# RWKV chunk operands: `front` and `back` merged into one `operands` stage built from PSUM accumulation, with a new phase plan and new buffer choices

A Trainium2 kernel in Tile, reviewed for correctness before it was run.

## The reference

~~~python
import jax, jax.numpy as jnp
from jax import lax
import numpy as np
D_MODEL = 1024
BATCH = 1
SEQ = 512
DEPTH = 2
N_MIXERS = 2
CHUNK = 64
RMS_EPS = 1e-6
RWKV_HEAD = 64
RWKV_HEADS = D_MODEL // RWKV_HEAD
DECAY_LORA = max(32, int(round(1.8 * D_MODEL ** 0.5 / 32)) * 32)
A_LORA = max(32, int(round(1.8 * D_MODEL ** 0.5 / 32)) * 32)
GATE_LORA = max(32, int(round(0.6 * D_MODEL ** 0.8 / 32)) * 32)
GN_EPS = 64e-5
N_SHIFT_MIX = 6
SGU_BLOCK = 128
D_SGU = D_MODEL
SGU_GROUPS = 8
SGU_GROUP_DIM = D_SGU // SGU_GROUPS
LN_EPS = 1e-5
D_FF = -(-8 * D_MODEL // (3 * 256)) * 256
N_A = (DEPTH + 1) // N_MIXERS + (0 if N_MIXERS == 2 else 0)
N_B = DEPTH // N_MIXERS
kernel_name = "rwkv7_sgu_interleaved_sandwich_trunk"
def _rmsnorm(x, g):
    x32 = x.astype(jnp.float32)
    y = x32 * lax.rsqrt(jnp.mean(x32 * x32, axis=-1, keepdims=True) + RMS_EPS)
    return (y * g.astype(jnp.float32)).astype(x.dtype)
def _token_shift(x):
    return jnp.pad(x[:, :-1], ((0, 0), (1, 0), (0, 0)))
def _rwkv7_scan(r, w, k, v, a, b):
    B, T, H, N = r.shape
    def step(S, inp):
        r_t, w_t, k_t, v_t, a_t, b_t = inp
        sa = jnp.einsum('bhij,bhj->bhi', S, a_t)
        S = (S * w_t[:, :, None, :]
             + sa[..., None] * b_t[:, :, None, :]
             + v_t[..., None] * k_t[:, :, None, :])
        y = jnp.einsum('bhij,bhj->bhi', S, r_t)
        return S, y
    xs = tuple(jnp.moveaxis(t, 1, 0) for t in (r, w, k, v, a, b))
    S0 = jnp.zeros((B, H, N, N), jnp.float32)
    _, y = lax.scan(step, S0, xs)
    return jnp.moveaxis(y, 0, 1)
def _rwkv7_time_mix(x, mix, w_rkv, w0, w1, w2, a0, a1, a2, g1, g2,
                    k_k, k_a, r_k, gn_w, gn_b, w_o):
    B, T, D = x.shape
    H, N = RWKV_HEADS, RWKV_HEAD
    f32 = jnp.float32
    xx = _token_shift(x) - x
    xs = x[None] + xx[None] * mix[:, None, None, :]
    r, k, v = jnp.einsum('cbtd,cde->cbte', xs[:3], w_rkv)
    xw, xa, xg = xs[3], xs[4], xs[5]
    w_raw = (w0 + jnp.tanh(xw @ w1) @ w2).astype(f32)
    w_log = -jax.nn.softplus(-w_raw) - 0.5
    decay = jnp.exp(-jnp.exp(w_log))
    a = jax.nn.sigmoid(a0 + (xa @ a1) @ a2)
    g = jax.nn.sigmoid(xg @ g1) @ g2
    heads = lambda t: t.reshape(B, T, H, N).astype(f32)
    kk = heads(k * k_k)
    kk = kk / jnp.maximum(jnp.sqrt(jnp.sum(kk * kk, axis=-1, keepdims=True)), 1e-12)
    k = k * (1.0 + (a - 1.0) * k_a)
    r_h, k_h, v_h, a_h = heads(r), heads(k), heads(v), heads(a)
    y = _rwkv7_scan(r_h, decay.reshape(B, T, H, N), k_h, v_h, -kk, kk * a_h)
    mu = jnp.mean(y, axis=-1, keepdims=True)
    var = jnp.mean(jnp.square(y - mu), axis=-1, keepdims=True)
    y = (y - mu) * lax.rsqrt(var + GN_EPS)
    y = y * gn_w.reshape(H, N).astype(f32) + gn_b.reshape(H, N).astype(f32)
    y = y + jnp.sum(r_h * k_h * r_k.astype(f32), axis=-1, keepdims=True) * v_h
    y = y.reshape(B, T, D).astype(x.dtype)
    return (y * g) @ w_o
def _sgu_mixer(x, w_in, b_in, ln_w, ln_b, ws, bs, w_out):
    B, T, D = x.shape
    h = jax.nn.gelu(x @ w_in + b_in, approximate=False)
    u, v = jnp.split(h, 2, axis=-1)
    v32 = v.astype(jnp.float32)
    mu = jnp.mean(v32, axis=-1, keepdims=True)
    var = jnp.mean(jnp.square(v32 - mu), axis=-1, keepdims=True)
    v = ((v32 - mu) * lax.rsqrt(var + LN_EPS) * ln_w.astype(jnp.float32)
         + ln_b.astype(jnp.float32)).astype(x.dtype)
    n_blk = T // SGU_BLOCK
    vb = v.reshape(B, n_blk, SGU_BLOCK, SGU_GROUPS, SGU_GROUP_DIM)
    chunk_id = jnp.arange(SGU_BLOCK) // CHUNK
    mask = chunk_id[None, :] <= chunk_id[:, None]
    ws_m = jnp.where(mask[None], ws, jnp.zeros((), ws.dtype))
    s = jnp.einsum('gij,bnjgc->bnigc', ws_m, vb) + bs.T[None, None, :, :, None]
    s = s.reshape(B, T, D_SGU)
    return (u * s) @ w_out
def _swiglu(x, w_gate, w_up, w_down):
    return (jax.nn.silu(x @ w_gate) * (x @ w_up)) @ w_down
def setup_inputs(seed: int = 0) -> dict:
    key = jax.random.key(seed)
    ks = jax.random.split(key, 32)
    D = D_MODEL
    nrm = lambda k, shape, scale: jax.random.normal(k, shape, jnp.float32) * scale
    return {
        "x": nrm(ks[0], (BATCH, SEQ, D), 1.0),
        "norm_gains": 1.0 + nrm(ks[1], (DEPTH, 4, D), 0.1),
        "rwkv_mix": jax.random.uniform(ks[2], (N_A, N_SHIFT_MIX, D), jnp.float32),
        "rwkv_w_rkv": nrm(ks[3], (N_A, 3, D, D), D ** -0.5),
        "rwkv_w0": jax.random.uniform(ks[4], (N_A, D), jnp.float32, -6.5, -1.5),
        "rwkv_w1": nrm(ks[5], (N_A, D, DECAY_LORA), D ** -0.5),
        "rwkv_w2": nrm(ks[6], (N_A, DECAY_LORA, D), 0.5 * DECAY_LORA ** -0.5),
        "rwkv_a0": nrm(ks[7], (N_A, D), 0.1),
        "rwkv_a1": nrm(ks[8], (N_A, D, A_LORA), D ** -0.5),
        "rwkv_a2": nrm(ks[9], (N_A, A_LORA, D), 0.5 * A_LORA ** -0.5),
        "rwkv_g1": nrm(ks[10], (N_A, D, GATE_LORA), D ** -0.5),
        "rwkv_g2": nrm(ks[11], (N_A, GATE_LORA, D), GATE_LORA ** -0.5),
        "rwkv_k_k": 0.85 + nrm(ks[12], (N_A, D), 0.05),
        "rwkv_k_a": 1.0 + nrm(ks[13], (N_A, D), 0.05),
        "rwkv_r_k": -0.04 + nrm(ks[14], (N_A, RWKV_HEADS, RWKV_HEAD), 0.02),
        "rwkv_gn_w": 1.0 + nrm(ks[15], (N_A, D), 0.1),
        "rwkv_gn_b": nrm(ks[16], (N_A, D), 0.02),
        "rwkv_w_o": nrm(ks[17], (N_A, D, D), D ** -0.5),
        "sgu_w_in": nrm(ks[18], (N_B, D, 2 * D_SGU), D ** -0.5),
        "sgu_b_in": nrm(ks[19], (N_B, 2 * D_SGU), 0.02),
        "sgu_ln_w": 1.0 + nrm(ks[20], (N_B, D_SGU), 0.1),
        "sgu_ln_b": nrm(ks[21], (N_B, D_SGU), 0.02),
        "sgu_ws": nrm(ks[22], (N_B, SGU_GROUPS, SGU_BLOCK, SGU_BLOCK), SGU_BLOCK ** -0.5),
        "sgu_bs": 1.0 + nrm(ks[23], (N_B, SGU_GROUPS, SGU_BLOCK), 0.1),
        "sgu_w_out": nrm(ks[24], (N_B, D_SGU, D), D_SGU ** -0.5),
        "ffn_w_gate": nrm(ks[25], (DEPTH, D, D_FF), D ** -0.5),
        "ffn_w_up": nrm(ks[26], (DEPTH, D, D_FF), D ** -0.5),
        "ffn_w_down": nrm(ks[27], (DEPTH, D_FF, D), D_FF ** -0.5),
    }
def reference(x, norm_gains,
              rwkv_mix, rwkv_w_rkv, rwkv_w0, rwkv_w1, rwkv_w2, rwkv_a0, rwkv_a1, rwkv_a2,
              rwkv_g1, rwkv_g2, rwkv_k_k, rwkv_k_a, rwkv_r_k, rwkv_gn_w, rwkv_gn_b, rwkv_w_o,
              sgu_w_in, sgu_b_in, sgu_ln_w, sgu_ln_b, sgu_ws, sgu_bs, sgu_w_out,
              ffn_w_gate, ffn_w_up, ffn_w_down):
    for i in range(DEPTH):
        j = i // N_MIXERS
        h = _rmsnorm(x, norm_gains[i, 0])
        if i % N_MIXERS == 0:
            h = _rwkv7_time_mix(h, rwkv_mix[j], rwkv_w_rkv[j], rwkv_w0[j], rwkv_w1[j],
                                rwkv_w2[j], rwkv_a0[j], rwkv_a1[j], rwkv_a2[j], rwkv_g1[j],
                                rwkv_g2[j], rwkv_k_k[j], rwkv_k_a[j], rwkv_r_k[j],
                                rwkv_gn_w[j], rwkv_gn_b[j], rwkv_w_o[j])
        else:
            h = _sgu_mixer(h, sgu_w_in[j], sgu_b_in[j], sgu_ln_w[j], sgu_ln_b[j],
                           sgu_ws[j], sgu_bs[j], sgu_w_out[j])
        x = x + _rmsnorm(h, norm_gains[i, 1])
        h = _rmsnorm(x, norm_gains[i, 2])
        h = _swiglu(h, ffn_w_gate[i], ffn_w_up[i], ffn_w_down[i])
        x = x + _rmsnorm(h, norm_gains[i, 3])
    return x
_drawn_inputs = setup_inputs
def setup_inputs(seed=0):
    import zlib
    import numpy as np
    out = dict(_drawn_inputs(seed))
    spreads = {}
    factors = {'rwkv_w1': 3.001,
     'rwkv_w2': 2.974,
     'rwkv_gn_b': 2.967,
     'sgu_b_in': 4.129,
     'sgu_ln_b': 7.808}
    for name, (base, spread) in spreads.items():
        noise = np.random.default_rng([zlib.crc32(name.encode()), seed]).standard_normal(out[name].shape)
        drawn = base * np.exp(spread * noise) if base else spread * noise
        out[name] = __import__('jax').numpy.asarray(drawn.astype(out[name].dtype))
    for name, factor in factors.items():
        out[name] = (out[name] * factor).astype(out[name].dtype)
    return out
~~~

## The kernel before

This version passed the check below.

Parts that the change does not touch are left out, as marked.

~~~python
from contextlib import ExitStack
import concourse.bass as bass
import concourse.tile as tile
from concourse import mybir
from concourse.masks import make_identity
F32 = mybir.dt.float32
F32R = mybir.dt.float32r
I32 = mybir.dt.int32
AF = mybir.ActivationFunctionType
ALU = mybir.AluOpType
P = 128
T = 512
D = 1024
KT = D // P
TT = T // P
H2 = 8
C = 64
NC = T // C
DFF = 2816
NJ = DFF // P
RMS_EPS = 1e-6
GN_EPS = 64e-5
LN_EPS = 1e-5
LN_HALF = -0.6931471805599453
BANKS_RWKV = dict(pa=(0,), pl=(1, 2), pt=(3, 4), pb=(5, 6), pe=(0, 7, 3, 4), us=(0,), yp=(7,), mp=(5,), pf=(6,),
                  h0=(1, 3, 5, 7), h1=(2, 4, 0, 6), tr=(1, 2))
BANKS = dict(pa=(3, 4, 0, 7), pb=(1, 2, 5, 6), h0=(1, 2, 5, 6), h1=(3, 4, 0, 7), tr=(1, 2, 5, 6))
SLOTS = 17
E2 = 7
PLAN = "P0 E0 P1 P2 E1 P3 I0 E2 E3 X0 F0 B0 V0 F1 V1 B1 S0 I1 F2 V2 S1 B2 N0 V3 F3 N1 S2 B3 N2 S3 N3".split()
XV = "xxxeeees"
XSLOTS = 13
LAG = 2
DECAY = 0.5 * 0.6065306597126334
class Norm:
    def __init__(self, trunk, col):
        self.k, self.col = trunk, col
        self.hT, self.xts, self.y = [], [], []
    def step(self, tt, xt):
# ... lines 40 to 45 left out
        for srcs in k.rows_T(xt, lambda n: k.bank("tr", n)):
            for kt, src in srcs:
                nc.scalar.activation(self.hT[kt][:, 0, tok], src, AF.Copy, scale=gain(kt))
            for kt, src in srcs:
                nc.vector.scalar_tensor_tensor(self.hT[kt][:, 1, tok], src, gain(kt), self.hT[kt][:, 0, tok].bitcast(F32),
                                               op0=ALU.mult, op1=ALU.subtract)
    def finish(self):
        k = self.k
        junk = k.sm.tile([P, D], F32, name="hn", tag="hn", bufs=2)
        for xt in self.xts:
            s = [k.sumsq(xt[:, c:c + 512], junk[:, c:c + 512]) for c in (0, 512)]
            y = k.sm.tile([P, 1], F32, name="y2", tag="y2", bufs=8)
            self.y.append(k.rsqrt1(s[1], k.part(s[0], 1.0 / D, RMS_EPS), 1.0 / D, y))
    def row(self):
        k, nc = self.k, self.k.nc
        t = k.sm.tile([P, D], F32, name="hn", tag="hn", bufs=2)
        yb, dg = t[:, 0:T], t[:, T:2 * T]
        pt = k.bank("tr", "yb")
        for tt in range(TT):
            nc.gpsimd.tensor_scalar(dg[:, tt * P:(tt + 1) * P], k.ident, self.y[tt][:, 0:1], None, op0=ALU.mult)
        nc.tensor.matmul(pt, k.ones, dg, start=True, stop=True)
        nc.scalar.copy(yb, pt)
        return yb
class Trunk:
    def __init__(self, ctx, tc, ins, out):
# ... lines 71 to 75 left out
        self.const = ep(tc.tile_pool(name="const", bufs=1))
        self.wp = ep(tc.tile_pool(name="wp", bufs=2))
        self.xp = ep(tc.tile_pool(name="xp", bufs=TT))
        self.f0p = ep(tc.tile_pool(name="f0p", bufs=2))
        self.gp = ep(tc.tile_pool(name="gp", bufs=2))
        self.sm = ep(tc.tile_pool(name="sm", bufs=4))
        self.sp = ep(tc.tile_pool(name="sp", bufs=1))
        self.wx, self.nw = None, 0
        self.side = nc.vector
        self.ps = ep(tc.tile_pool(name="ps", bufs=1, space=bass.MemoryType.PSUM))
        self.tags, self.turn = BANKS_RWKV, {}
        self.ident = self.const.tile([P, P], F32, name="ident")
        make_identity(nc, self.ident)
        self.ones = self.const.tile([P, P], F32, name="ones")
        nc.gpsimd.memset(self.ones, 1.0)
        nc.scalar.activation(self.small("rr"), self.ones[:, 0:1], AF.Sqrt)
    def bank(self, tag, name):
# ... lines 93 to 95 left out
        return self.ps.tile([P, 512], F32, name=name, tag=f"b{use[n % len(use)]}", bufs=1)
# ... lines 97 to 102 left out
    def slot(self, shape, dt, name, tag="s"):
        if tag == "x":
            return self.sx.tile(shape, dt, name=name, tag="x", bufs=XSLOTS)
        return self.sp.tile(shape, dt, name=name, tag="s", bufs=SLOTS)
    def split(self, hi, lo, src):
        self.nc.scalar.copy(hi, src)
        self.nc.vector.tensor_tensor(lo, src, hi.bitcast(F32), op=ALU.subtract)
    def weight(self, src, pool=False, spare=None):
        nc = self.nc
        shape = [P] + list(src.shape[1:])
        raw = self.wp.tile(shape, F32, name="wraw", tag="wraw", bufs=2)
# ... lines 114 to 118 left out
        else:
            hi = wp.tile(shape, F32R, name="whi", tag="whi", bufs=2)
            lo = wp.tile(shape, F32R, name="wlo", tag="wlo", bufs=2)
# ... lines 122 to 132 left out
    def rsqrt(self, ss, n, scale, eps):
        nc, sm = self.nc, self.sm
        v = nc.vector
        a = sm.tile([P, n], F32, name="nr_a", tag="nr_a")
        v.tensor_scalar(a, ss, scale, eps, op0=ALU.mult, op1=ALU.add)
        h = sm.tile([P, n], I32, name="nr_h", tag="nr_h")
        v.tensor_scalar(h, a.bitcast(I32), 1, None, op0=ALU.arith_shift_right)
        y = sm.tile([P, n], F32, name="nr_y", tag="nr_y")
        v.tensor_scalar(y.bitcast(I32), h, -1.0, float(0x5F3759DF), op0=ALU.mult, op1=ALU.add)
        t = sm.tile([P, n], F32, name="nr_t", tag="nr_t")
# ... lines 143 to 147 left out
    def bcast_row(self, row):
        t = self.gp.tile([P, D], F32, name="gain", tag="gain", bufs=2)
        self.nc.gpsimd.dma_start(out=t, in_=row.partition_broadcast(P))
        return t
    def small(self, name):
        return self.sm.tile([P, 1], F32, name=name, tag=name, bufs=6 if name in ("rc", "rh") else 4)
    def sumsq(self, src, junk):
        s = self.small("ss")
        self.nc.scalar.activation(junk, src, AF.Square, accum_out=s)
# ... lines 157 to 187 left out
    def out_proj(self, acts, wrows, nk, row, xts, store=None, tail=3, norm=None, spare=None):
# ... lines 189 to 209 left out
        def post0(tt, junk):
            acc = accs[0][tt]
            s = self.sumsq(acc, junk)
            if tt % 2 == 0:
                f0.append(self.f0p.tile([P, 2, 512], F32, name="f0", tag="f0", bufs=2))
# ... lines 215 to 229 left out
        hn_tile = lambda: self.sm.tile([P, D], F32, name="hn", tag="hn", bufs=2)
# ... lines 231 to 250 left out
    def ffn(self, li, xts, norm, store=None, nxt=None):
# ... lines 252 to 264 left out
        for j in range(NJ):
# ... lines 266 to 275 left out
            sg = self.fp.tile([P, T], F32, name="sg", tag="sg", bufs=1)
# ... lines 277 to 285 left out
    def load_features(self):
# ... lines 287 to 294 left out
        for n, group in enumerate(groups):
            size = sum(cnt for _, _, cnt in group)
            rows = self.slot([P, D], F32, "frows")[0:size, 0:P]
            vecT = self.const.tile([P, size], F32, name=f"vecT{n}")
# ... lines 299 to 306 left out
        def turn(n):
            vecT, rows, size = turns[n]
            pt = self.bank("pl", "vt")
            nc.tensor.transpose(pt[:, 0:size], rows, self.ident[0:size, 0:size])
            nc.vector.tensor_copy(vecT, pt[:, 0:size])
        turn(0)
        self.features = lambda: turn(1)
    def rwkv(self, x0, nxt):
        nc, i, tc = self.nc, self.i, self.tc
        v, a, g = nc.vector, nc.scalar, nc.gpsimd
        mm = nc.tensor.matmul
        with ExitStack() as ctx:
            ep = ctx.enter_context
            rp = ep(tc.tile_pool(name="rp", bufs=1))
            dp = ep(tc.tile_pool(name="dp", bufs=1, space=bass.MemoryType.DRAM))
            Vd = dp.tile([T, D], F32, name="Vd")
            sa = [dp.tile([P, 2, NC, 2, C], F32, name="sa") for _ in range(4)]
            sb = [dp.tile([P, 2, NC, 2, C], F32, name="sb") for _ in range(4)]
            od = dp.tile([KT, P, T], F32, name="od")
            Td = [dp.tile([P, 16, C], F32, name="Td") for _ in range(4)]
            def e(name, shape=(P, T), dt=F32):
                return rp.tile(list(shape), dt, name=name, tag="e", bufs=2)
            def el(name, shape=(P, T), dt=F32):
                return rp.tile(list(shape), dt, name=name, tag="el", bufs=2)
            def e2(name, shape=(P, 2, T), dt=F32):
                return rp.tile(list(shape), dt, name=name, tag="e2", bufs=E2)
            def s4(name, shape, dt=F32):
                return self.slot(shape, dt, name)
            def xslot(name, shape, dt=F32):
                return self.xp.tile(shape, dt, name=name, tag="x", bufs=TT)
            def gslot(name, shape):
                return self.gp.tile(shape, F32, name=name, tag="gain", bufs=2)
            mk2 = rp.tile([P, 2, C], F32, name="mk2")
            g.memset(mk2, 1.0)
            for r in (0, 64):
                for j, op in ((0, ALU.is_gt), (1, ALU.is_ge)):
                    g.affine_select(out=mk2[r:r + 64, j, :], in_=mk2[r:r + 64, j, :], compare_op=op,
                                    fill=0.0, base=0, pattern=[[1, C]], channel_multiplier=-1)
            rmask = rp.tile([P, NC, C], mybir.dt.bfloat16, name="rmask")
            g.memset(rmask, 1.0)
            g.memset(rmask[:, :, 0:1], 0.0)
            bones = rp.tile([P, P], F32, name="bones")
            g.memset(bones, 0.0)
            g.memset(bones[0:64, 0:64], 1.0)
            g.memset(bones[64:128, 64:128], 1.0)
            lnh = rp.tile([P, 1], F32, name="lnh")
            g.memset(lnh, LN_HALF)
            hsel = rp.tile([P, 2], F32, name="hsel")
# ... lines 355 to 357 left out
            id32 = rp.tile([P, 32], F32, name="id32")
            g.memset(id32, 0.0)
            for r in range(0, P, 32):
                a.copy(id32[r:r + 32], self.ident[r:r + 32, r:r + 32])
            LA = rp.tile([P, 2, 2, NC, 32], F32, name="LA")
            LB = rp.tile([P, 2, 2, NC, 32], F32, name="LB")
            f16 = rp.tile([P, 1], F32, name="f16")
            for r in range(0, P, 32):
                a.copy(f16[r:r + 32], mk2[r:r + 32, 0, (16 if r % 64 == 0 else 48):][:, 0:1])
            w1 = s4("w1", [P, KT, 2, 64])
            nc.sync.dma_start(out=w1[:, :, 0], in_=i["rwkv_w1"][0].rearrange("(kt p) n -> p kt n", p=P))
            nc.sync.dma_start(out=w1[:, :, 1], in_=i["rwkv_a1"][0].rearrange("(kt p) n -> p kt n", p=P))
            h = [s4("h", [P, 2, 513]) for _ in range(4)]
            for t in h:
                g.memset(t[:, :, 0:1], 0.0)
            for tt in range(TT):
                hn = e2("hn", (P, D))
                s = [self.sumsq(x0[tt][:, c:c + 512], hn[:, c:c + 512]) for c in (0, 512)]
                y = self.rsqrt1(s[1], self.part(s[0], 1.0 / D, RMS_EPS), 1.0 / D)
# ... lines 377 to 379 left out
                for q, srcs in enumerate(self.rows_T(hn, lambda n: self.bank("pe", n))):
                    for kt, src in srcs:
                        dst = h[kt // 2][:, kt % 2, 1 + tt * P:1 + (tt + 1) * P]
                        gn = self.vec["g00"][:, kt:kt + 1]
                        if q:
                            a.activation(dst, src, AF.Copy, scale=gn)
                        else:
                            v.tensor_scalar(dst, src, gn, None, op0=ALU.mult)
            self.features()
            halfb = rp.tile([P, 2, KT], F32, name="halfb")
            v.tensor_scalar(halfb[:, 0, :], self.vec["rwkv_w0"], 0.5, None, op0=ALU.mult)
            v.tensor_scalar(halfb[:, 1, :], self.vec["rwkv_a0"], -0.5, None, op0=ALU.mult)
            hka = rp.tile([P, 2, KT], F32, name="hka")
            v.tensor_scalar(hka[:, 0, :], self.vec["rwkv_k_a"], -1.0, None, op0=ALU.mult)
            v.tensor_scalar(hka[:, 1, :], self.vec["rwkv_k_a"], -1.0, 2.0, op0=ALU.mult, op1=ALU.add)
            nkk = rp.tile([P, KT], F32, name="nkk")
# ... lines 396 to 398 left out
            omix = rp.tile([P, 48], F32, name="omix")
# ... lines 400 to 440 left out
            hid = rp.tile([P, 2, T], F32R, name="hid", tag="hid", bufs=1)
# ... lines 442 to 456 left out
            sg = rp.tile([P, 2, T], F32R, name="sg")
            sgb = rp.tile([96, T], F32R, name="sgb")
# ... lines 459 to 506 left out
            def small_split(name, src_fn, b):
                raw = rp.tile([P, 2 * P], F32, name=name, tag="ss_raw", bufs=1)
                src_fn(raw, slice(b * 2 * P, (b + 1) * 2 * P))
                hi = rp.tile([P, 2 * P], F32R, name=name + "h", tag="ss_hi", bufs=2)
                lo = rp.tile([P, 2 * P], F32R, name=name + "l", tag="ss_lo", bufs=2)
# ... lines 512 to 521 left out
            def early(b, k, r):
                with tc.high_priority():
                    wh, wl = small_split("wa2", load_wa2, b)
                    pc = rp.tile([P, 2, NC], F32, name="pc", tag="pc", bufs=4)
                    pr = lambda q: 2 * b + q
                    fcs = lambda q: slice(q * P, (q + 1) * P)
                    tw, ta = (self.f0p.tile([P, 2, T], F32, name=n, tag="f0", bufs=2) for n in ("tw", "ta"))
# ... lines 529 to 560 left out
                    kk = k
                    for q in q2:
                        v.scalar_tensor_tensor(kk[:, q, :], k[:, q, :], nkk[:, pr(q):pr(q) + 1], ri[:, q, :], op0=ALU.mult, op1=ALU.mult)
                    sv = lambda t: flat(t).rearrange("p (c t) -> p c t", t=C)
# ... lines 565 to 567 left out
                    v.tensor_tensor(flat(kk), flat(kk), flat(Pi), op=ALU.mult)
                    for q in q2:
                        ll = self.bank("pe", "ll")
                        for c in range(NC):
                            for hd in range(2):
                                mm(ll[head[hd], c * C:(c + 1) * C], kk[head[hd], q, c * C:(c + 1) * C], ma[head[hd], q, c * C:(c + 1) * C],
                                   start=True, stop=True)
                        lv = ll.rearrange("p (c t) -> p c t", t=C)
                        for z in (0, 64):
                            a.copy(LA[z:z + 32, b % 2, q], lv[z:z + 32, :, 0:32])
                            a.copy(LB[z:z + 32, b % 2, q], lv[z:z + 32, :, 32:64])
                            a.copy(LA[z + 32:z + 64, b % 2, q], lv[z + 32:z + 64, :, 32:64])
                    bps = self.bank("pe", "bps")
                    for q in q2:
                        v.scalar_tensor_tensor(ta[:, q, :], r[:, q, :], fv("rwkv_r_k", pr(q)), kp[:, q, :], op0=ALU.mult, op1=ALU.mult)
                        for c in range(NC):
                            tt, par = c // 2, c % 2
                            mm(bps[par * 64:par * 64 + 64, (tt * 2 + q) * 2:(tt * 2 + q) * 2 + 2], ta[:, q, c * C:(c + 1) * C],
                               hsel, start=True, stop=True)
                    BN = rp.tile([P, TT, 2, 2], F32, name="bn", tag="bn", bufs=4)
                    v.tensor_copy(BN.rearrange("p t q h -> p (t q h)"), bps[:, 0:16])
                    v.tensor_tensor(sv(r), sv(r), Ppf[:, :, 1:C + 1], op=ALU.mult)
                    v.tensor_tensor(flat(kp), flat(kp), flat(Pi), op=ALU.mult)
                    for n, t in enumerate((ma, r)):
                        nc.sync.dma_start(out=sa[b][:, :, :, n, :].rearrange("p q c t -> p (q c) t"), in_=sv(t))
                    for hd in range(2):
                        for n, t in ((hd, kk), (1 - hd, kp)):
                            nc.sync.dma_start(out=sb[b][head[hd], :, :, n, :].rearrange("p q c t -> p (q c) t"), in_=sv(t)[head[hd]])
                    return dict(pc=pc, BN=BN)
            def front(b, o):
                MV, ST, BX = {}, {}, {}
                for hh in range(2):
                    st = ST[hh] = e2("ST", (P, 2, 4, 2, C))
                    nc.sync.dma_start(out=st.rearrange("p q c n t -> p q (c n t)"),
                                      in_=sb[b][:, :, 4 * hh:4 * hh + 4].rearrange("p q c n t -> p q (c n t)"))
                    for q in q2:
                        mv = MV[hh, q] = s4("MV", [P, 4, 2, 2, C])
                        for hd in range(2):
                            g.memset(mv[head[1 - hd], :, :, hd], 0.0)
                            nc.sync.dma_start(out=mv[head[hd], :, :, hd].rearrange("p c n t -> p (c n) t"),
                                              in_=sa[b][head[hd], q, 4 * hh:4 * hh + 4].rearrange("p c n t -> p (c n) t"))
                for hh, q in units:
                    st, mv = ST[hh][:, q], MV[hh, q]
                    bx = BX[hh, q] = s4("BX", [P, 4, 4, C])
                    for hd in range(2):
                        g.tensor_copy(bx[head[hd], 2 + hd], self.ident[head[hd], head[hd]].unsqueeze(1).broadcast_to([64, 4, C]))
                    for hd in range(2):
                        rows, other = head[hd], head[1 - hd]
                        lm = self.bank("pl", "lm")
                        for cc in range(4):
                            mm(lm[:, cc * P:(cc + 1) * P], st[:, cc].rearrange("p n t -> p (n t)"), mv[:, cc, :, hd, :], start=True, stop=True)
                        lv = lm.rearrange("p (c a t) -> p c a t", c=4, a=2)
                        v.tensor_tensor(mv[other, :, :, hd], lv[other],
                                        mk2[other].unsqueeze(1).broadcast_to([64, 4, 2, C]), op=ALU.mult)
                        a.copy(bx[rows, 1], lv[rows, :, 1, :])
                    v.tensor_tensor(bx[:, 1], bx[:, 1], mk2[:, 1:2, :].broadcast_to([P, 4, C]), op=ALU.mult)
                    sf = st.rearrange("p c n t -> p c (n t)")
                    pt = self.bank("pl", "bkt")
                    for cc in range(4):
                        nc.tensor.transpose(pt[:, cc * P:(cc + 1) * P], sf[:, cc], self.ident)
                    pv = pt.rearrange("p (c h f) -> p c h f", c=4, h=2)
                    for hd in range(2):
                        rows, other = head[hd], head[1 - hd]
                        a.copy(bx[rows, 0], pv[rows, :, hd])
                        a.copy(bx[other, 2 + hd], pv[other, :, hd])
                o.update(MV=MV, BX=BX)
            def inverses(n):
                Dm = self.sm.tile([P, 2, 528], F32, name="hn", tag="hn", bufs=2)
                g.memset(full(Dm), 0.0)
                g.memset(Dm.rearrange("p b r -> p (b r)")[:, 0:1024:33], 1.0)
                LX = e2("LX", (P, 2, 528))
                LAu, LBu = (t.rearrange("p b q c t -> p (b q c) t") for t in (LA, LB))
# ... lines 640 to 643 left out
                for j in range(15):
                    m = 15 - j
                    tm = rp.tile([P, 2, 64], F32, name="tm", tag="tm", bufs=1)
                    tv = tm[:, :, 0:m * (j + 1)].rearrange("p b (i c) -> p b i c", c=j + 1)
                    v.tensor_tensor(tv, LXd[:, :, j + 1:16, j:j + 1].broadcast_to([P, 2, m, j + 1]),
                                    Dmd[:, :, j:j + 1, 0:j + 1].broadcast_to([P, 2, m, j + 1]), op=ALU.mult)
                    v.tensor_tensor(Dmd[:, :, j + 1:16, 0:j + 1], Dmd[:, :, j + 1:16, 0:j + 1], tv, op=ALU.add)
                Dn = self.sm.tile([P, 32, 32], F32, name="hn", tag="hn", bufs=2)
                Dt = e2("Dt", (P, 32, 32))
                v.transpose(Dn.rearrange("p u s -> p s u"), full(Dm).rearrange("p t s -> p s t"))
                v.transpose(Dt.rearrange("p u t -> p t u"), full(Dm))
                for b in (0, 1):
                    merge(2 * n + b, *(t[:, 16 * b:16 * b + 16] for t in (LAu, LBu, Dn, Dt)))
            def merge(b, LAu, LBu, Dn, Dt):
                Tt = s4("Tt", [P, 16, C])
                for z in (32, 96):
                    g.memset(Tt[z:z + 32, :, 0:32], 0.0)
                quarters = [(64 * hd + 32 * x, hd, x) for hd in q2 for x in q2]
                Qp = self.bank("pt", "Qp")
                for u in range(16):
                    for z, hd, x in quarters:
                        mm(Qp[z:z + 32, u * 32:(u + 1) * 32], LAu[z:z + 32, u, :], Dn[z:z + 32, u, :], start=True, stop=True)
                Qs = el("Qs", (P, 16, 32))
                v.tensor_tensor(Qs, Qp.rearrange("p (u s) -> p u s", s=32), id32.unsqueeze(1).broadcast_to([P, 16, 32]), op=ALU.add)
                Np = self.bank("pt", "Np")
                Tp = self.bank("pt", "Tp")
                for u in range(16):
                    for z in (0, 64):
                        mm(Np[z:z + 32, u * 32:(u + 1) * 32], Dt[z:z + 32, u, :], Qs[z:z + 32, u, :], start=True, stop=True)
                for u in range(16):
                    for z, hd, x in quarters:
                        mm(Tp[z:z + 32, u * 32:(u + 1) * 32], Qs[z:z + 32, u, :], Dt[z:z + 32, u, :], start=True, stop=True)
                Dn2 = el("Dn2", (P, 16, 32))
                for z in (0, 64):
                    a.copy(Dn2[z:z + 32].rearrange("p u s -> p (u s)"), Np[z:z + 32, :])
                for z, hd, x in quarters:
                    (a.copy if x else v.tensor_copy)(Tt[z:z + 32, :, 32 * x:32 * x + 32],
                                                     Tp[z:z + 32, :].rearrange("p (u t) -> p u t", t=32))
                Q2p = self.bank("pt", "Q2p")
                for u in range(16):
                    for z in (0, 64):
                        mm(Q2p[z + 32:z + 64, u * 32:(u + 1) * 32], LBu[z:z + 32, u, :], Dn2[z:z + 32, u, :], start=True, stop=True)
                Q2 = el("Q2", (P, 16, 32))
                a.copy(Q2[32:64].rearrange("p u s -> p (u s)"), Q2p[32:64, :])
                v.tensor_copy(Q2[96:128].rearrange("p u s -> p (u s)"), Q2p[96:128, :])
                T2p = self.bank("pt", "T2p")
                for u in range(16):
                    for z in (0, 64):
                        mm(T2p[z:z + 32, u * 32:(u + 1) * 32], Q2[z + 32:z + 64, u, :], Tt[z + 32:z + 64, u, 32:64], start=True, stop=True)
                for z, cp in ((0, a.copy), (64, v.tensor_copy)):
                    cp(Tt[z:z + 32, :, 32:64], T2p[z:z + 32, :].rearrange("p (u t) -> p u t", t=32))
                nc.sync.dma_start(out=Td[b], in_=Tt)
            def back(b, o):
                MV, BX = o["MV"], o["BX"]
                Tt = s4("Tt", [P, 16, C])
                nc.sync.dma_start(out=Tt, in_=Td[b])
                MVt = {}
                for hh in range(2):
                    mt = gslot("MVt", [P, 2, 4, P])
                    for q in q2:
                        pt = self.bank("pl", "mvt")
                        for cc in range(4):
                            nc.tensor.transpose(pt[:, cc * P:(cc + 1) * P], MV[hh, q][:, cc, 0].rearrange("p h t -> p (h t)"),
                                                self.ident)
                        MVt[hh, q] = mt[:, q]
                        a.copy(mt[:, q].rearrange("p c f -> p (c f)"), pt)
                for hh, q in units:
                    mp, mt, mv, bx = self.bank("mp" if b else "pt", "mp"), MVt[hh, q], MV[hh, q], BX[hh, q]
                    for cc in range(4):
                        for rows in head:
                            mm(mp[rows, cc * P:(cc + 1) * P], Tt[rows, q * NC + 4 * hh + cc, :], mt[rows, cc, :], start=True, stop=True)
                    a.copy(mt.rearrange("p c f -> p (c f)"), mp)
                    for hd in range(2):
                        rows, other = head[hd], head[1 - hd]
                        gh = self.bank("pt", "gh")
                        for cc in range(4):
                            mm(gh[:, cc * P:(cc + 1) * P], mt[rows, cc, :], bx[rows, 0:2, cc, :], start=True, stop=True)
                        gv = gh.rearrange("p (c a t) -> p a c t", c=4, a=2)
                        v.tensor_tensor(mv[:, :, 0, hd], gv[:, 0], bx[:, 2 + hd], op=ALU.add)
                        v.tensor_tensor(mv[:, :, 1, hd], gv[:, 1], mv[:, :, 1, hd], op=ALU.add)
            def scan(b, o, then=None):
                MV, pc = o["MV"], o["pc"]
                Y = xslot("Y", [P, TT, 2, P])
                def new_su(c):
                    su = rp.tile([P, 2, 2, C], F32, name="su", tag="su", bufs=4)
                    vv = Vd[c * C:(c + 1) * C, 2 * b * P:2 * b * P + 2 * P].rearrange("t (q h v) -> t q h v", q=2, h=2)
                    for hd in range(2):
                        nc.sync.dma_start(out=su[64 * (1 - hd):64 * (1 - hd) + 64, :, hd, :], in_=vv[:, :, hd, :])
                        if c == 0:
                            g.memset(su[64 * hd:64 * hd + 64, :, hd, :], 0.0)
                    return su
                su = new_su(0)
                for c in range(NC):
                    hh, cc = c // 4, c % 4
                    tt, par = c // 2, c % 2
                    if c < NC - 1:
                        nsu = new_su(c + 1)
                        us = self.bank("us", "us")
                        for q in q2:
                            for hd in range(2):
                                rows = slice(64 * hd, 64 * hd + 64)
                                mm(us[rows, q * C:(q + 1) * C], MV[hh, q][:, cc, 0, hd, :], su[:, q, hd, :], start=True, stop=True)
                        v.tensor_tensor(nsu[0:64, :, 0, :], us[0:64, 0:2 * C].rearrange("p (q v) -> p q v", q=2),
                                        pc[0:64, :, c:c + 1].broadcast_to([64, 2, C]), op=ALU.mult)
                        for q in q2:
                            a.activation(nsu[64:128, q, 1, :], us[64:128, q * C:(q + 1) * C], AF.Copy,
                                         scale=pc[64:128, q, c:c + 1])
                    if par == 0:
                        yp = self.bank("yp", "Yp")
                    yr = slice(64 * par, 64 * par + 64)
                    for q in q2:
                        for hd in range(2):
                            yc = slice(q * P + hd * C, q * P + hd * C + C)
                            mm(yp[yr, yc], MV[hh, q][:, cc, 1, hd, :], su[:, q, hd, :], start=True, stop=True)
                    if par == 1:
                        a.copy(Y[:, tt].rearrange("p q f -> p (q f)"), yp[:, 0:2 * P])
                    if c < NC - 1:
                        su = nsu
                    if then and c == NC // 2 - 1:
                        then(Y)
                return Y
            def group_norm(Y, tts):
# ... lines 766 to 769 left out
                mu = self.sm.tile([P, n4], F32, name="mu", tag="mu", bufs=2)
                v.tensor_reduce(mu, y4, axis=mybir.AxisListType.X, op=ALU.add)
                v.tensor_scalar(mu, mu, 1.0 / 64, None, op0=ALU.mult)
                v.tensor_tensor(y4, y4, mu.unsqueeze(2).broadcast_to([P, n4, C]), op=ALU.subtract)
                sq = self.sm.tile([P, n4, C], F32, name="hn", tag="hn", bufs=2)
                a.activation(sq.rearrange("p q v -> p (q v)"), yf, AF.Square)
                va = self.sm.tile([P, n4], F32, name="va", tag="va", bufs=2)
                v.tensor_reduce(va, sq, axis=mybir.AxisListType.X, op=ALU.add)
                rs = self.rsqrt(va, n4, 1.0 / 64, GN_EPS)
                v.tensor_tensor(y4, y4, rs.unsqueeze(2).broadcast_to([P, n4, C]), op=ALU.mult)
            def bonus(b, o):
                fs = slice(b * 2 * P, (b + 1) * 2 * P)
                Vn = self.sm.tile([P, TT, 2, 2, C], F32, name="hn", tag="hn", bufs=2)
                nc.sync.dma_start(out=Vn.rearrange("p t q h v -> p t (q h v)"),
                                  in_=Vd.rearrange("(t p) f -> p t f", p=P)[:, :, fs])
                obs = []
                for q in range(2):
                    v.tensor_tensor(Vn[:, :, q], Vn[:, :, q], o["BN"][:, :, q].unsqueeze(3).broadcast_to([P, TT, 2, C]), op=ALU.mult)
                    vt = self.bank("pf", "vt")
                    for tt in range(TT):
                        nc.tensor.transpose(vt[:, tt * P:(tt + 1) * P], Vn[:, tt, q].rearrange("p h v -> p (h v)"), self.ident)
                    ob = e("ob")
                    a.activation(ob, vt, AF.Identity, bias=fv("rwkv_gn_b", 2 * b + q))
                    obs.append(ob)
                return obs
            def gate_weights(b):
                fs = slice(b * 2 * P, (b + 1) * 2 * P)
                gh, gl = small_split("g2", load_g2, b)
                raw = rp.tile([96, 2 * P], F32, name="g2r", tag="ss_raw", bufs=1)
                for r in (0, 32, 64):
                    nc.sync.dma_start(out=raw[r:r + 32], in_=i["rwkv_g2"][0][P:160, fs])
                gx = rp.tile([96, 2 * P], F32R, name="g2x", tag="g2x", bufs=1)
                a.copy(gx, raw)
                v.tensor_tensor(gx[32:64], raw[32:64], gx[32:64].bitcast(F32), op=ALU.subtract)
                return gh, gl, gx
            def gated(b, Y, q, ob, w, tts):
                tok = slice(tts[0] * P, (tts[-1] + 1) * P)
                n = len(tts) * P
                gh, gl, gx = w
                fc = slice(q * P, (q + 1) * P)
                yt = self.bank("pf", "yt")
                for j, tt in enumerate(tts):
                    nc.tensor.transpose(yt[:, j * P:(j + 1) * P], Y[:, tt, q, :], self.ident)
                v.scalar_tensor_tensor(ob[:, tok], yt[:, 0:n], fv("rwkv_gn_w", 2 * b + q), ob[:, tok], op0=ALU.mult, op1=ALU.add)
                gps = self.bank("pf", "gate")
                self.mm3(gps[:, 0:n], (gh[:, fc], gl[:, fc]), (sg[:, 0, tok], sg[:, 1, tok]), True, False)
                mm(gps[:, 0:n], gx[:, fc], sgb[:, tok], start=False, stop=True)
                v.tensor_tensor(ob[:, tok], gps[:, 0:n], ob[:, tok], op=ALU.mult)
            def finish(b, o, Y):
                tts = (0, 1, 2, 3)
                group_norm(Y, tts)
                w = gate_weights(b)
                for q, ob in enumerate(bonus(b, o)):
                    gated(b, Y, q, ob, w, tts)
                    nc.sync.dma_start(out=od[2 * b + q], in_=ob)
            OB, GW = [], []
            def finish_half(b, o, Y, tts):
                group_norm(Y, tts)
                for q, ob in enumerate(OB):
                    gated(b, Y, q, ob, GW[0], tts)
            g_hidden()
            xk = mixed_split(1, "xxxxssss")
            xr, kr, ops, Y = None, {}, {}, {}
            for n in PLAN:
                f, b = n[0], int(n[1])
                if f == "P":
# ... lines 836 to 838 left out
                    kr[b] = kr_proj(b)
                elif f == "E":
                    ops[b] = early(b, *kr[b])
                elif f == "X":
                    xs = mixed_split(2, XV)
                elif f == "V":
                    v_proj(xs, [b])
                elif f == "I":
                    inverses(b)
                elif f == "F":
                    front(b, ops[b])
                elif f == "B":
                    back(b, ops[b])
                elif f == "S":
                    if b == 3:
                        GW.append(gate_weights(b))
                        OB.extend(bonus(b, ops[b]))
                    Y[b] = scan(b, ops[b], (lambda y: finish_half(b, ops[b], y, (0, 1))) if b == 3 else None)
                elif b == 3:
                    finish_half(b, ops[b], Y[b], (2, 3))
                else:
                    finish(b, ops[b], Y[b])
            oT = {}
            def acts(k):
                if k not in oT:
                    if k < 6 and k % 2 == 0:
                        oraw = s4("oraw", [P, 2, T])
                        nc.sync.dma_start(out=oraw, in_=od[k:k + 2].rearrange("q p t -> p q t"))
                        oT["raw"] = [oraw[:, 0, :], oraw[:, 1, :]]
                    oT[k] = s4("oT", [P, 2, T], F32R)
                    src = OB[k - 6] if k >= 6 else oT["raw"][k % 2]
                    for tok in (slice(0, 256), slice(256, 512)) if k >= 6 else (slice(0, 512),):
                        self.split(oT[k][:, 0, tok], oT[k][:, 1, tok], src[:, tok])
                return oT[k][:, 0, :], oT[k][:, 1, :]
            xts = [self.xp.tile([P, D], F32, name="x", tag="x", bufs=TT) for _ in range(TT)]
            for t in range(TT):
                nc.sync.dma_start(out=xts[t], in_=i["x"][0, t * P:(t + 1) * P, :])
            wo = i["rwkv_w_o"][0].rearrange("(u j p) n -> u p j n", p=P, j=2)
            norm = self.prenorm("g02") if nxt else None
            self.out_proj(acts, lambda u: wo[u], KT, i["norm_gains"][0, 1], xts, norm=norm, spare=e2)
            return xts, norm
    def sgu(self, xts, norm, nxt):
        nc, i = self.nc, self.i
        v, a, g = nc.vector, nc.scalar, nc.gpsimd
        mm = nc.tensor.matmul
        w_in = i["sgu_w_in"][0]
        hT = norm.hT
# ... lines 886 to 897 left out
        for half in range(2):
# ... lines 899 to 909 left out
            for tt in range(TT):
                v.scalar_tensor_tensor(vt[tt][:, hc], acc[tt], norm.y[tt][:, 0:1], bv[:, hc], op0=ALU.mult, op1=ALU.add)
                s = self.sm.tile([P, 1], F32, name="vs", tag="vs", bufs=8)
# ... lines 913 to 915 left out
        for tt in range(TT):
            mu = self.sm.tile([P, 2], F32, name="lmu", tag="lmu")
            v.tensor_tensor(mu[:, 0:1], sums[0][tt], sums[1][tt], op=ALU.add)
            v.tensor_scalar(mu[:, 1:2], mu[:, 0:1], -1.0 / D, None, op0=ALU.mult)
            junk = self.sm.tile([P, D], F32, name="hn", tag="hn", bufs=2)
# ... lines 921 to 937 left out
        for m in range(8):
# ... lines 939 to 941 left out
            t = self.fp.tile([P, T], F32, name="sg", tag="sg", bufs=1)
# ... lines 943 to 950 left out
def build(tc, ins, out, only=None):
    with ExitStack() as ctx:
        k = Trunk(ctx, tc, ins, out)
        nc = tc.nc
        xts = [k.xp.tile([P, D], F32, name="x", tag="x", bufs=TT) for t in range(TT)]
# ... lines 956 to 961 left out
        if only != "rwkv":
            k.tags = BANKS
            k.fp = ctx.enter_context(tc.tile_pool(name="fp", bufs=1))
            k.wx = ctx.enter_context(tc.tile_pool(name="wx", bufs=2))
            k.sx = ctx.enter_context(tc.tile_pool(name="sx", bufs=1))
# ... lines 967 to 984 left out
_INS = ["x", "norm_gains", "rwkv_mix", "rwkv_w_rkv", "rwkv_w0", "rwkv_w1", "rwkv_w2", "rwkv_a0", "rwkv_a1", "rwkv_a2",
# ... lines 986 to 988 left out
_OUTS = [((1, 512, 1024), "float32")]
def kernel(**inputs):
# ... lines 991 to 995 left out
    for name in _INS:
        arr = np.ascontiguousarray(inputs[name])
        arrays[f"in_{name}_dram"] = arr
        ins[name] = nc.dram_tensor(f"in_{name}_dram", arr.shape, mybir.dt.from_np(arr.dtype), kind="ExternalInput").ap()
    outs = [nc.dram_tensor(f"out_{n}_dram", shape, mybir.dt.from_np(np.dtype(dt)), kind="ExternalOutput").ap()
# ... lines 1001 to 1006 left out
~~~

## The change

The two stages that prepared the scan's stationary operands are replaced by one, `operands`. It loads the scaled a/r and k/b streams whole and forms the transposes and score blocks as small matmuls. The identity, `kp`, `r` and masked-score terms are added inside PSUM by identity matmuls, so two plain copies per unit fill `MV`. This removes the zero fills, the `BX` tiles and several vector adds. `PLAN`, `XV` and a few buffers (`ob`, `g2x`) are rearranged so that operand work overlaps value projections and scans.

~~~diff
--- before.py
+++ after.py
@@ -26,10 +26,10 @@
                   h0=(1, 3, 5, 7), h1=(2, 4, 0, 6), tr=(1, 2))
 BANKS = dict(pa=(3, 4, 0, 7), pb=(1, 2, 5, 6), h0=(1, 2, 5, 6), h1=(3, 4, 0, 7), tr=(1, 2, 5, 6))
 SLOTS = 17
 E2 = 7
-PLAN = "P0 E0 P1 P2 E1 P3 I0 E2 E3 X0 F0 B0 V0 F1 V1 B1 S0 I1 F2 V2 S1 B2 N0 V3 F3 N1 S2 B3 N2 S3 N3".split()
-XV = "xxxeeees"
+PLAN = "P0 E0 P1 P2 E1 P3 I0 E2 E3 X0 O0 V0 O1 V1 S0 V2 O2 I1 S1 N0 V3 O3 S2 N1 N2 S3 N3".split()
+XV = "xxeeesss"
 XSLOTS = 13
 LAG = 2
 DECAY = 0.5 * 0.6065306597126334
 class Norm:
@@ -341,8 +341,13 @@
             for r in (0, 64):
                 for j, op in ((0, ALU.is_gt), (1, ALU.is_ge)):
                     g.affine_select(out=mk2[r:r + 64, j, :], in_=mk2[r:r + 64, j, :], compare_op=op,
                                     fill=0.0, base=0, pattern=[[1, C]], channel_multiplier=-1)
+            mkl = rp.tile([P, C], F32, name="mkl")
+            g.memset(mkl, 1.0)
+            for r in (0, 64):
+                g.affine_select(out=mkl[r:r + 64], in_=mkl[r:r + 64], compare_op=ALU.is_gt, fill=0.0, base=0, pattern=[[-1, C]],
+                                channel_multiplier=1)
             rmask = rp.tile([P, NC, C], mybir.dt.bfloat16, name="rmask")
             g.memset(rmask, 1.0)
             g.memset(rmask[:, :, 0:1], 0.0)
             bones = rp.tile([P, P], F32, name="bones")
@@ -593,45 +598,8 @@
                     for hd in range(2):
                         for n, t in ((hd, kk), (1 - hd, kp)):
                             nc.sync.dma_start(out=sb[b][head[hd], :, :, n, :].rearrange("p q c t -> p (q c) t"), in_=sv(t)[head[hd]])
                     return dict(pc=pc, BN=BN)
-            def front(b, o):
-                MV, ST, BX = {}, {}, {}
-                for hh in range(2):
-                    st = ST[hh] = e2("ST", (P, 2, 4, 2, C))
-                    nc.sync.dma_start(out=st.rearrange("p q c n t -> p q (c n t)"),
-                                      in_=sb[b][:, :, 4 * hh:4 * hh + 4].rearrange("p q c n t -> p q (c n t)"))
-                    for q in q2:
-                        mv = MV[hh, q] = s4("MV", [P, 4, 2, 2, C])
-                        for hd in range(2):
-                            g.memset(mv[head[1 - hd], :, :, hd], 0.0)
-                            nc.sync.dma_start(out=mv[head[hd], :, :, hd].rearrange("p c n t -> p (c n) t"),
-                                              in_=sa[b][head[hd], q, 4 * hh:4 * hh + 4].rearrange("p c n t -> p (c n) t"))
-                for hh, q in units:
-                    st, mv = ST[hh][:, q], MV[hh, q]
-                    bx = BX[hh, q] = s4("BX", [P, 4, 4, C])
-                    for hd in range(2):
-                        g.tensor_copy(bx[head[hd], 2 + hd], self.ident[head[hd], head[hd]].unsqueeze(1).broadcast_to([64, 4, C]))
-                    for hd in range(2):
-                        rows, other = head[hd], head[1 - hd]
-                        lm = self.bank("pl", "lm")
-                        for cc in range(4):
-                            mm(lm[:, cc * P:(cc + 1) * P], st[:, cc].rearrange("p n t -> p (n t)"), mv[:, cc, :, hd, :], start=True, stop=True)
-                        lv = lm.rearrange("p (c a t) -> p c a t", c=4, a=2)
-                        v.tensor_tensor(mv[other, :, :, hd], lv[other],
-                                        mk2[other].unsqueeze(1).broadcast_to([64, 4, 2, C]), op=ALU.mult)
-                        a.copy(bx[rows, 1], lv[rows, :, 1, :])
-                    v.tensor_tensor(bx[:, 1], bx[:, 1], mk2[:, 1:2, :].broadcast_to([P, 4, C]), op=ALU.mult)
-                    sf = st.rearrange("p c n t -> p c (n t)")
-                    pt = self.bank("pl", "bkt")
-                    for cc in range(4):
-                        nc.tensor.transpose(pt[:, cc * P:(cc + 1) * P], sf[:, cc], self.ident)
-                    pv = pt.rearrange("p (c h f) -> p c h f", c=4, h=2)
-                    for hd in range(2):
-                        rows, other = head[hd], head[1 - hd]
-                        a.copy(bx[rows, 0], pv[rows, :, hd])
-                        a.copy(bx[other, 2 + hd], pv[other, :, hd])
-                o.update(MV=MV, BX=BX)
             def inverses(n):
                 Dm = self.sm.tile([P, 2, 528], F32, name="hn", tag="hn", bufs=2)
                 g.memset(full(Dm), 0.0)
                 g.memset(Dm.rearrange("p b r -> p (b r)")[:, 0:1024:33], 1.0)
@@ -692,36 +660,67 @@
                         mm(T2p[z:z + 32, u * 32:(u + 1) * 32], Q2[z + 32:z + 64, u, :], Tt[z + 32:z + 64, u, 32:64], start=True, stop=True)
                 for z, cp in ((0, a.copy), (64, v.tensor_copy)):
                     cp(Tt[z:z + 32, :, 32:64], T2p[z:z + 32, :].rearrange("p (u t) -> p u t", t=32))
                 nc.sync.dma_start(out=Td[b], in_=Tt)
-            def back(b, o):
-                MV, BX = o["MV"], o["BX"]
+            def operands(b, o):
                 Tt = s4("Tt", [P, 16, C])
                 nc.sync.dma_start(out=Tt, in_=Td[b])
-                MVt = {}
+                MV = o["MV"] = {}
+                idh = [self.ident[h, h] for h in head]
                 for hh in range(2):
-                    mt = gslot("MVt", [P, 2, 4, P])
+                    ar, st = (e2(n, (P, 2, 4, 2, C)) for n in ("ar", "st"))
+                    for t, src in ((ar, sa), (st, sb)):
+                        nc.sync.dma_start(out=t.rearrange("p q c n t -> p q (c n t)"),
+                                          in_=src[b][:, :, 4 * hh:4 * hh + 4].rearrange("p q c n t -> p q (c n t)"))
                     for q in q2:
-                        pt = self.bank("pl", "mvt")
+                        mv = MV[hh, q] = s4("MV", [P, 4, 2, 2, C])
+                        mts = gslot("MVt", [P, 2, 4, 2, C])
+                        mo, mt = mts[:, 0].rearrange("p c x t -> p x c t", x=2), mts[:, 1]
+                        W = s4("W", [P, 3, 4, C])
+                        R = [self.bank("pl", "R") for _ in range(2)]
                         for cc in range(4):
-                            nc.tensor.transpose(pt[:, cc * P:(cc + 1) * P], MV[hh, q][:, cc, 0].rearrange("p h t -> p (h t)"),
-                                                self.ident)
-                        MVt[hh, q] = mt[:, q]
-                        a.copy(mt[:, q].rearrange("p c f -> p (c f)"), pt)
-                for hh, q in units:
-                    mp, mt, mv, bx = self.bank("mp" if b else "pt", "mp"), MVt[hh, q], MV[hh, q], BX[hh, q]
-                    for cc in range(4):
-                        for rows in head:
-                            mm(mp[rows, cc * P:(cc + 1) * P], Tt[rows, q * NC + 4 * hh + cc, :], mt[rows, cc, :], start=True, stop=True)
-                    a.copy(mt.rearrange("p c f -> p (c f)"), mp)
-                    for hd in range(2):
-                        rows, other = head[hd], head[1 - hd]
-                        gh = self.bank("pt", "gh")
+                            for h in range(2):
+                                mm(R[h][:, cc * C:(cc + 1) * C], st[head[h], q, cc].rearrange("p n t -> p (n t)"),
+                                   ar[head[h], q, cc, 1, :], start=True, stop=True)
+                        for h in range(2):
+                            v.tensor_tensor(W[:, 1 + h], R[h][:, 0:4 * C].rearrange("p (c t) -> p c t", t=C),
+                                            mk2[:, 1:2, :].broadcast_to([P, 4, C]), op=ALU.mult)
+                        A = self.bank("pl", "A").rearrange("p (x c t) -> p x c t", x=2, c=4)
                         for cc in range(4):
-                            mm(gh[:, cc * P:(cc + 1) * P], mt[rows, cc, :], bx[rows, 0:2, cc, :], start=True, stop=True)
-                        gv = gh.rearrange("p (c a t) -> p a c t", c=4, a=2)
-                        v.tensor_tensor(mv[:, :, 0, hd], gv[:, 0], bx[:, 2 + hd], op=ALU.add)
-                        v.tensor_tensor(mv[:, :, 1, hd], gv[:, 1], mv[:, :, 1, hd], op=ALU.add)
+                            for h in range(2):
+                                mm(A[head[h], 1, cc, :], ar[head[h], q, cc, 0, :], st[head[h], q, cc, 1 - h, :], start=True, stop=True)
+                            for h in range(2):
+                                mm(A[head[h], 0, cc, :], ar[head[h], q, cc, 0, :], idh[h], start=True, stop=True)
+                        v.tensor_tensor(mo[:, 1], A[:, 1], mkl.unsqueeze(1).broadcast_to([P, 4, C]), op=ALU.mult)
+                        a.copy(mo[:, 0], A[:, 0])
+                        B = self.bank("pl", "bT")
+                        for cc in range(4):
+                            for h in range(2):
+                                mm(B[head[h], cc * C:(cc + 1) * C], st[head[h], q, cc, h, :], idh[h], start=True, stop=True)
+                        a.copy(W[:, 0].rearrange("p c t -> p (c t)"), B[:, 0:4 * C])
+                        mp = self.bank("mp" if b else "pt", "mp").rearrange("p (c x t) -> p c x t", c=4, x=2)
+                        for cc in range(4):
+                            for x in range(2):
+                                for h in range(2):
+                                    mm(mp[head[h], cc, h if x == 0 else 1 - h, :], Tt[head[h], q * NC + 4 * hh + cc, :], mo[head[h], x, cc, :],
+                                       start=True, stop=True)
+                        a.copy(mt.rearrange("p c x t -> p (c x t)"), mp.rearrange("p c x t -> p (c x t)"))
+                        G = [self.bank("pt", "G").rearrange("p (c x t) -> p c x t", c=4, x=2) for _ in range(2)]
+                        for cc in range(4):
+                            for h in range(2):
+                                mm(G[h][:, cc], mt[head[h], cc].rearrange("p x t -> p (x t)"), W[head[h], 0:2 + h:1 + h, cc, :],
+                                   start=cc == 0, stop=False)
+                            for h in range(2):
+                                mm(G[h][head[h], cc, 0, :], idh[h], idh[h], start=False, stop=False)
+                            for h in range(2):
+                                mm(G[h][head[1 - h], cc, 0, :], st[head[h], q, cc, 1 - h, :], idh[h], start=False, stop=False)
+                            for h in range(2):
+                                mm(G[h][head[h], cc, 1, :], idh[h], ar[head[h], q, cc, 1, :], start=False, stop=cc == 3)
+                        for cc in range(4):
+                            for h in range(2):
+                                mm(G[h][head[1 - h], cc, 1, :], self.ident[:, head[1 - h]], W[:, 1 + h, cc, :], start=False, stop=cc == 3)
+                        for h, cp in ((0, a.copy), (1, v.tensor_copy)):
+                            cp(mv[:, :, :, h], G[h])
             def scan(b, o, then=None):
                 MV, pc = o["MV"], o["pc"]
                 Y = xslot("Y", [P, TT, 2, P])
                 def new_su(c):
@@ -787,9 +786,9 @@
                     v.tensor_tensor(Vn[:, :, q], Vn[:, :, q], o["BN"][:, :, q].unsqueeze(3).broadcast_to([P, TT, 2, C]), op=ALU.mult)
                     vt = self.bank("pf", "vt")
                     for tt in range(TT):
                         nc.tensor.transpose(vt[:, tt * P:(tt + 1) * P], Vn[:, tt, q].rearrange("p h v -> p (h v)"), self.ident)
-                    ob = e("ob")
+                    ob = (el if b == 3 else e)("ob")
                     a.activation(ob, vt, AF.Identity, bias=fv("rwkv_gn_b", 2 * b + q))
                     obs.append(ob)
                 return obs
             def gate_weights(b):
@@ -797,9 +796,9 @@
                 gh, gl = small_split("g2", load_g2, b)
                 raw = rp.tile([96, 2 * P], F32, name="g2r", tag="ss_raw", bufs=1)
                 for r in (0, 32, 64):
                     nc.sync.dma_start(out=raw[r:r + 32], in_=i["rwkv_g2"][0][P:160, fs])
-                gx = rp.tile([96, 2 * P], F32R, name="g2x", tag="g2x", bufs=1)
+                gx = rp.tile([96, 2 * P], F32R, name="g2x", tag="g2x", bufs=2)
                 a.copy(gx, raw)
                 v.tensor_tensor(gx[32:64], raw[32:64], gx[32:64].bitcast(F32), op=ALU.subtract)
                 return gh, gl, gx
             def gated(b, Y, q, ob, w, tts):
@@ -844,12 +843,10 @@
                 elif f == "V":
                     v_proj(xs, [b])
                 elif f == "I":
                     inverses(b)
-                elif f == "F":
-                    front(b, ops[b])
-                elif f == "B":
-                    back(b, ops[b])
+                elif f == "O":
+                    operands(b, ops[b])
                 elif f == "S":
                     if b == 3:
                         GW.append(gate_weights(b))
                         OB.extend(bonus(b, ops[b]))
~~~

## The check

The check is the build for the chip, then a run in the instruction-level simulator with its race detector on. The run must end, and the outputs must be finite and agree with the reference within bounds. The ways it can end:

A. it passes
B. a data race: two accesses to the same memory (SBUF, PSUM or DRAM) that nothing orders, a PSUM bank conflict among them
C. a semaphore race: a wait that different increments can meet, or an increment or clear that is not ordered with a wait and can change what the wait sees
D. deadlock or hang: instructions wait on each other for ever, whether the build finds the cycle, the simulator stops, or the run times out
E. NaN or inf turns up in an output or on the way
F. wrong values: finite, but they differ from the reference by more than the check allows
G. a read of memory that was never written or still holds another tile's data, or an access out of bounds
H. the build refuses the kernel: no space, an operand or instruction that the hardware rules do not allow, or a check of the builder such as low-precision accumulation
I. the chip stops the program with an error

## The review, before the run

**DRAM hand-over of the inverse, `Td` (least trusted).**
- The only writer is the end of `merge`: `nc.sync.dma_start(out=Td[b], in_=Tt)`. It is reached through `inverses(n)`, which calls `merge(2 * n + b, ...)` for b in (0, 1). So `I0` writes `Td[0]` and `Td[1]`, and `I1` writes `Td[2]` and `Td[3]`.
- The only reader is now at the top of `operands`: `nc.sync.dma_start(out=Tt, in_=Td[b])`.
- The new plan reads `... S0 V2 O2 I1 S1 N0 V3 O3 ...`. `O0` and `O1` follow `I0`, and `O3` follows `I1`. `O2` stands before `I1`, so it reads `Td[2]` before any instruction has written it.
- The old plan had `S0 I1 F2 V2 S1 B2`. `F2` did not touch `Td`, and `B2`, which did, came after `I1`.
- Tile derives dependencies from program order. For `Td[2]` it sees a read with no earlier writer, then a write that must wait for that read. It cannot turn this into a read after the write, and the later write is never read.
- The damage is total. `Tt` is the stationary operand of every `mp` matmul for b = 2, so `mt`, both `G` banks and all four `MV` tiles of b = 2 inherit it. `S2` carries it into `Y[2]`, then `od[4]` and `od[5]`. The output projection contracts over those features, so every output is affected.
- Never-written memory holds NaN in the simulator. The fault may be reported as an uninitialised read or as the NaN that follows. A tile read before the write that gives it a slot could also stop the build.

**Mathematics of `operands`: safe.**
- `R[h]` gives kk·r on `head[h]` and kp·r on the other half. The mask `mk2[:, 1:2]` keeps s ≤ t, as before.
- `A[:, 1]` is laid out [t, s]. `mkl` has value p − col and `is_gt`, so it keeps s < t, the transpose of the old strict mask.
- The column choice `h if x == 0 else 1 - h` in `mp` reproduces the old transposed order.
- `W[head[h], 0:2 + h:1 + h]` selects planes 0,1 for h=0 and 0,2 for h=1, which are kkᵀ and the masked kk·r.
- The four added terms (I, kpᵀ, r, masked kp·r) match the old adds. `ident[:, head[1 - h]]` selects the correct rows of `W`.

**PSUM accumulation in `G`: safe.**
- Only the cc=0 matmul has `start`, and it covers all 128 partitions, so it clears the whole bank's bits. Later columns find clear bits and overwrite, then accumulate. This is the "first_mm only on the first matmul" idiom of the Trainium skill's PSUM page.
- Both partition halves of each bank receive a `stop` at cc=3.
- K=64 matmuls from the two row halves go to different `R` and `G` banks. `A`, `B` and `mp` use separate output halves. The last term uses K=128, which avoids a second row tile in the same bank.

**PSUM slots: safe.** Each unit takes four `pl` banks in turn, and `R` is consumed before `A` and `bT` reuse its banks. For b=0, `mp` and `G` share banks 3 and 4, and `mp` is drained by `a.copy(mt...)` before the `G` that reuses its bank.

**SBUF slots: no cycle found.**
- `e2`: three tiles for `xs` plus two `ar` and two `st` make 7 of 7. `I1` needs only `LX` and `Dt`.
- `x`: two for `xs` plus `Y0` and `Y1` make 4. `Y2` comes after `N0` and `V3`.
- `s`: about 3 + 8 + Tt + W, under 17.
- `gain`: one tile per unit, two buffers.
- `el` for the b=3 `ob` is taken after the last merge.

**Space.** `mkl` adds 256 B and the second `g2x` adds 1 KiB per partition. The full budget is not visible, so a small risk stays.

**Races.** `sa` and `sb` are written in `E*`, before every `O*`. All these tiles are tracked.

Chances: A 3%, B 2%, C 1%, D 9%, E 27%, F 4%, G 44%, H 9%, I 1%.

Forecast: G

## The result

The version produced NaN or inf.

~~~text
NonfiniteError: Td_130 has 131072 nan elements, 100%
~~~

## The repair

A later version passed the same check. Against the failing version:

~~~diff
--- before.py
+++ after.py
@@ -21,19 +21,19 @@
 RMS_EPS = 1e-6
 GN_EPS = 64e-5
 LN_EPS = 1e-5
 LN_HALF = -0.6931471805599453
 BANKS_RWKV = dict(pa=(0,), pl=(1, 2), pt=(3, 4), pb=(5, 6), pe=(0, 7, 3, 4), us=(0,), yp=(7,), mp=(5,), pf=(6,),
                   h0=(1, 3, 5, 7), h1=(2, 4, 0, 6), tr=(1, 2))
 BANKS = dict(pa=(3, 4, 0, 7), pb=(1, 2, 5, 6), h0=(1, 2, 5, 6), h1=(3, 4, 0, 7), tr=(1, 2, 5, 6))
 SLOTS = 17
 E2 = 7
-PLAN = "P0 E0 P1 P2 E1 P3 I0 E2 E3 X0 O0 V0 O1 V1 S0 V2 O2 I1 S1 N0 V3 O3 S2 N1 N2 S3 N3".split()
+PLAN = "P0 E0 P1 P2 E1 P3 I0 E2 E3 X0 O0 V0 O1 V1 S0 I1 O2 V2 S1 N0 V3 O3 S2 N1 N2 S3 N3".split()
 XV = "xxeeesss"
 XSLOTS = 13
 LAG = 2
 DECAY = 0.5 * 0.6065306597126334
 class Norm:
     def __init__(self, trunk, col):
         self.k, self.col = trunk, col
         self.hT, self.xts, self.y = [], [], []
     def step(self, tt, xt):
~~~

## Why

**The fault.** `PLAN` runs the phases in the order in which its words stand. The changed plan has `S0 V2 O2 I1 S1 N0 V3 O3`.

`O2` calls `operands(2, ...)`, which begins with `nc.sync.dma_start(out=Tt, in_=Td[b])` and so reads `Td[2]`. The only printed line that writes `Td` is the last one of `merge`: `nc.sync.dma_start(out=Td[b], in_=Tt)`. `merge` is called from `inverses(n)` as `merge(2 * n + b, ...)` for b in (0, 1). `I0` therefore writes `Td[0]` and `Td[1]`, and `I1` writes `Td[2]` and `Td[3]`.

The four reads compare with their writes as follows:
- `O0` and `O1` come after `I0`.
- `O3` comes after `I1`.
- `O2` comes before `I1`.

Only `Td[2]` is read with no write before it in the code. Tile takes dependencies from the order in which the code issues accesses, so it can only make the later write wait for the read.

The version before had `I1 F2 V2 S1 B2`. There the `Td` read was in `back`, and `I1` stood before both `F2` and `B2`. The earlier stage, `front`, never touched `Td`. When the two were merged into `operands`, the read moved into the merged stage, and the new plan places `O2` before `I1`.

**The message.** `Td_130 has 131072 nan elements, 100%` fits exactly. Each `Td` tile is `[P, 16, C]`, which is 128 × 16 × 64 = 131072 elements. The simulator fills memory that was never written with NaN, so a tile that nothing has written is wholly NaN.

The 100% also rules out a `Td` that `merge` had written from bad arithmetic. `merge` sets `Tt[z:z + 32, :, 0:32]` to 0.0 for z in (32, 96), and no later line writes those blocks. A written tile would hold 2 × 32 × 16 × 32 = 32768 zeros, a quarter of it. It could be at most 75% NaN.

The message names the buffer and not the instruction that read it. It also does not print which of the four tiles carries the number 130. That it is `Td[2]`, read by the load in `operands`, follows from the plan order above.

**The repair.** One line differs: `PLAN` now has `S0 I1 O2 V2 S1`. `I1` stands before `O2`, so all four `Td` tiles are written before they are read, and Tile orders each read after its write. This cures the cause and does not merely silence the check: the values loaded are now the inverses that `inverses(1)` computes. The later version passed, so the new algebra, the PSUM accumulation in `G` and the buffer choices stand as they are.

The same line also moves `V2` from before `O2` to after it. No printed line but the one in `merge` writes `Td`, so by the printed code that move has no part in removing the NaN. Whether `S0 V2 I1 O2 S1` would pass as well is not run. The evidence does not settle whether `V2` was moved for slots, for overlap or for neither.

## On a chip

Yes, by the code: the load of `Td[2]` would take whatever that DRAM holds, and nothing makes the load wait for `I1`. The bytes might be finite, in which case this load would bring in no NaN, and the values for b = 2 would be wrong unless the bytes happened to be the right inverses; the output projection and the norms after it would spread wrong values to the output. No chip run is shown.

## The review in hindsight

The review found the cause and put it first: "`O2` stands before `I1`, so it reads `Td[2]` before any instruction has written it." Writing out which `inverses` call fills which `Td` tile, and setting that against the plan, decided it.

The letter was wrong: it forecast G, and the result is E. The review had written "Never-written memory holds NaN in the simulator. The fault may be reported as an uninitialised read or as the NaN that follows", and then gave G more weight than E.

Never-written memory the simulator fills with NaN. The review's own account has `Td[2]` not yet written by anything when it is read, and here that read ended as the NaN case, E.

Its side remark that "A tile read before the write that gives it a slot could also stop the build" did not come about either. The checks of algebra, banks and slots agree with the passing repair.

## What to carry to other kernels

When two stages are merged, the merged stage needs every outside input that either one needed, at the place where the new plan puts it. List each buffer that passes between phases with the phase that writes it and the phase that reads it, and walk the new plan once for every index. Tile orders conflicting accesses as the code issues them, so a read placed before its producer is not repaired. In the simulator, a DRAM buffer that is 100% NaN, including elements its writer always sets to zero, points to a missing or late write and not to bad arithmetic.
